# A change to a kernel

A Trainium2 kernel in Tile. Each change is traced through the code before it is run; then its result is given, and at the end why.

## The inputs

From the reference program:

~~~python
D_MODEL = 1024
BATCH = 1
SEQ = 256
DEPTH = 4
DEC_BATCH = 1
DEC_SEQ = 64
PAST_LEN = 256
CHUNK = 64
N_MIXERS = 3
N_RET = (DEPTH + 2) // 3
N_POOL = (DEPTH + 1) // 3
N_ATT = DEPTH // 3
D_FF = 2816
EPS = 1e-6
RET_HEADS = 4
RET_DK = D_MODEL // RET_HEADS
RET_DV = 2 * D_MODEL // RET_HEADS
ROPE_BASE = 10000.0
POOL_WINDOWS = (2, 4, 8, 16)
POOL_GROUPS = 4
POOL_GC = D_MODEL // POOL_GROUPS
POOL_BUF = 15
ATT_HEADS = 16
ATT_HD = D_MODEL // ATT_HEADS
LEFT_CHUNKS = 8
BAND_ROWS = LEFT_CHUNKS * CHUNK
REL_MIN = -(CHUNK - 1)
REL_MAX = 256
REL_SIZE = REL_MAX - REL_MIN + 1
NEG_INF = -1e30
kernel_name = 'hybrid_streaming_encoder_step'
F32 = jnp.float32
_drawn_inputs = setup_inputs
def setup_inputs(seed: int = 0) -> dict:
    key = jax.random.key(seed)
    ks = jax.random.split(key, 26)
    def nrm(k, shape, scale):
        return jax.random.normal(k, shape, F32) * scale
    wc = min(BAND_ROWS, PAST_LEN)
    d = D_MODEL
    return {
        'x_prompt': nrm(ks[0], (BATCH, SEQ, d), 1.0),
        'x_sample': nrm(ks[1], (DEC_BATCH, DEC_SEQ, d), 1.0),
        'c_prompt': nrm(ks[2], (BATCH, d), 1.0),
        'c_sample': nrm(ks[3], (DEC_BATCH, d), 1.0),
        'state_ret': nrm(ks[4], (N_RET, DEC_BATCH, RET_HEADS, RET_DK, RET_DV), 0.5),
        'state_pool': nrm(ks[5], (N_POOL, DEC_BATCH, POOL_BUF, d), 1.0),
        'cache_att_k': nrm(ks[6], (N_ATT, DEC_BATCH, wc, ATT_HEADS, ATT_HD), 1.0),
        'cache_att_v': nrm(ks[7], (N_ATT, DEC_BATCH, wc, ATT_HEADS, ATT_HD), 1.0),
        'norm_g': 1.0 + nrm(ks[8], (DEPTH, 3, d), 0.02),
        'ada_w': nrm(ks[9], (DEPTH, d, 9 * d), 0.5 * d ** -0.5),
        'ada_b': nrm(ks[10], (DEPTH, 9 * d), 0.02),
        'ffn1_w_in': nrm(ks[11], (DEPTH, d, 2 * D_FF), d ** -0.5),
        'ffn1_w_out': nrm(ks[12], (DEPTH, D_FF, d), D_FF ** -0.5),
        'ffn2_w_in': nrm(ks[13], (DEPTH, d, 2 * D_FF), d ** -0.5),
        'ffn2_w_out': nrm(ks[14], (DEPTH, D_FF, d), D_FF ** -0.5),
        'ret_w_in': nrm(ks[15], (N_RET, d, 6 * d), d ** -0.5),
        'ret_w_out': nrm(ks[16], (N_RET, 2 * d, d), (2 * d) ** -0.5),
        'ret_gn_g': 1.0 + nrm(ks[17], (N_RET, RET_HEADS, RET_DV), 0.02),
        'pool_w': nrm(ks[18], (N_POOL, POOL_GROUPS, POOL_GC, POOL_GC), POOL_GC ** -0.5),
        'pool_b': nrm(ks[19], (N_POOL, d), 0.02),
        'pool_scale': 1.0 + nrm(ks[20], (N_POOL, d), 0.02),
        'att_w_qkv': nrm(ks[21], (N_ATT, d, 3 * d), d ** -0.5),
        'att_w_o': nrm(ks[22], (N_ATT, d, d), d ** -0.5),
        'att_q_g': 1.0 + nrm(ks[23], (N_ATT, ATT_HD), 0.02),
        'att_k_g': 1.0 + nrm(ks[24], (N_ATT, ATT_HD), 0.02),
        'att_rel_bias': nrm(ks[25], (N_ATT, ATT_HEADS, REL_SIZE), 0.5),
    }
def setup_inputs(seed=0):
    import zlib
    import numpy as np
    out = dict(_drawn_inputs(seed))
    spreads = {}
    factors = {'cache_att_k': 2.8, 'ret_gn_g': 8.0, 'pool_b': 4.746, 'pool_scale': 8.0, 'att_q_g': 8.0}
    for name, (base, spread) in spreads.items():
        noise = np.random.default_rng([zlib.crc32(name.encode()), seed]).standard_normal(out[name].shape)
        drawn = base * np.exp(spread * noise) if base else spread * noise
        out[name] = __import__('jax').numpy.asarray(drawn.astype(out[name].dtype))
    for name, factor in factors.items():
        out[name] = (out[name] * factor).astype(out[name].dtype)
    return out
~~~

## The kernel

This version passes the check below. Parts that the changes do not touch are left out, as marked.

~~~python
import heapq
from collections import deque
from contextlib import ExitStack
import numpy as np
import concourse.bass as bass
import concourse.tile as tile
from concourse import mybir
from concourse._compat import with_exitstack
F32 = mybir.dt.float32
F32R = mybir.dt.float32r
I32 = mybir.dt.int32
AF = mybir.ActivationFunctionType
ALU = mybir.AluOpType
AX = mybir.AxisListType
PSUM = bass.MemoryType.PSUM
P = 128
D = 1024
KT = D // P
NP_, NS = 256, 64
NT = NP_ + NS
SEQS = ((0, NP_), (NP_, NT))
TOKT = ((0, 128), (128, 256), (256, 320))
NB = NT + 2
# ... lines 24 to 26 left out
FT = DFF // P
EPS = 1e-6
RH, RDK, RDV = 4, 256, 512
WINDOWS = (2, 4, 8, 16)
NBUF = 15
NPAIR = 8
HD = 64
REL_MIN, REL_MAX = -63, 256
NEG = -1e30
GAMMA = [1.0 - 2.0 ** (-5.0 - h) for h in range(RH)]
# ... lines 37 to 46 stand in the diff
def sub_tiles(kind, layer):
    j = layer // 3
    out = []
    if kind in ("ffn1", "ffn2"):
        wi, wo = kind + "_w_in", kind + "_w_out"
        for m in range(FT):
            for kt in range(KT):
                out.append((wi, layer, kt, m * P))
                out.append((wi, layer, kt, DFF + m * P))
        for m in range(KT):
            for kt in range(FT):
                out.append((wo, layer, kt, m * P))
    elif kind == "ret":
        for h in range(RH):
            for base, n, w in ((0, 2, RDK), (D, 2, RDK), (2 * D, 4, RDV), (4 * D, 4, RDV)):
# ... lines 62 to 68 stand in the diff
                for m in range(2):
                    out.append(("pool_w", (j, g), kt, m * P))
    else:
        for hp, part in att_columns():
# ... lines 73 to 89 stand in the diff
        starts.append(n)
        n += len(sub_tiles(kind, layer)) // 8
    return starts, n
def ada_plan(subs):
    starts, total = chunk_starts(subs)
    due, room = {}, [0.0] * total
    for n, (kind, layer) in enumerate(subs):
        w_in = {"ffn1": 44, "ffn2": 44, "ret": 48, "att": 24, "pool": 0}[kind]
        due[3 * n + 2] = starts[n] + w_in
        if n + 1 < len(subs):
# ... lines 100 to 102 left out
        for c in range(size):
            if 3 <= c < size - 2:
                room[starts[n] + c] = (ROOM_IN if c < w_in else ROOM_OUT)[kind[:3]]
# ... lines 106 to 117 left out
    at = 1.0
    for i, v in enumerate(on_pe):
        rest = min((due[u] - 2 - at) / (KT / PE_STEP * (k + 1)) for k, u in enumerate(on_pe[i:]))
        for kt in range(0, KT, PE_STEP):
            plan.setdefault(int(at), []).append(("a", v, kt))
            at += max(0.0, rest)
    return plan
def ada_layout(subs):
    return {v: what for todo in ada_plan(subs).values() for what, v, _ in todo} | {0: "a", 1: "a"}
class Consts:
    def __init__(self):
        self.at, self.parts, self.n = {}, [], 0
    def add(self, name, a):
        a = np.asarray(a, np.float32).reshape(P, -1)
        self.at[name] = (self.n, self.n + a.shape[1])
        self.parts.append(a)
        self.n += a.shape[1]
def constants():
# ... lines 136 to 142 left out
    own = (np.arange(P) >= NP_ - NPOOL + P) & (np.arange(P) < NT - NPOOL + P)
# ... lines 144 to 146 left out
def tables():
    c = Consts()
    half = RDK // 2
    inv = np.float32(10000.0) ** (-np.arange(half, dtype=np.float32) / np.float32(half))
    ang = np.arange(NT, dtype=np.float32)[None, :] * inv.astype(np.float32)[:, None]
# ... lines 152 to 161 left out
    c.add("qdec", np.broadcast_to(g ** (np.arange(NS) + 1.0)[None, None, :], (P, RH, NS)))
    return c
def windows():
    out = np.zeros((P, 4, 448))
    for g, w in enumerate(WINDOWS):
# ... lines 167 to 171 left out
        for i in range(NS):
# ... lines 173 to 176 left out
            out[first + NT + 1, g, c] = min(i + 1, w) / w - 1.0
    return out.astype(np.float32)
CONSTS, TABLES = constants(), tables()
class Stream:
    def __init__(self, k, subs):
        self.k, self.nc = k, k.nc
        self.plan = ada_plan(subs)
        _, self.total = chunk_starts(subs)
        self.units = [("a", 1, kt) for kt in range(KT)]
        self.units += [("a", 0, kt) for kt in range(6)] + [("m", 0)] + [("a", 0, kt) for kt in range(6, 8)]
        self.units += [("m", c) for c in range(1, min(AHEAD, self.total))]
        for n in range(self.total):
            todo = self.plan.get(n, [])
            if n + AHEAD < self.total:
                self.units.append(("m", n + AHEAD))
            self.units += [("a", v, i + kt) for what, v, i in todo if what == "a" for kt in range(PE_STEP)]
# ... lines 193 to 196 left out
        self.chunk, self.pos = -1, 8
        for _ in range(NRAW):
            self.load()
    def load(self):
        if self.next_load >= len(self.units):
            return
        u = self.units[self.next_load]
        self.next_load += 1
        t = self.k.raw.tile([P, 1024], F32, tag="raw", name="raw")
        src = self.k.wmain[u[1]] if u[0] == "m" else self.k.wada[u[1], u[2]]
        self.nc.sync.dma_start(out=t, in_=src)
        self.loaded.append((u, t))
# ... lines 209 to 218 left out
    def split_lo(self, c):
        if c < self.total:
            hi, t = self.split_t[c]
            lo = self.k.split.tile([P, 1024], F32R, tag="lo", name="lo")
            self.nc.vector.tensor_tensor(out=lo, in0=t, in1=hi.bitcast(F32), op=ALU.subtract)
            self.load()
            self.split_t[c][1] = lo
    def next_tile(self):
        return self.next_tiles(1)
    def next_tiles(self, n):
        if self.pos == 8:
            self.split_t.pop(self.chunk, None)
            self.chunk += 1
            self.pos = 0
            self.split_hi(self.chunk + AHEAD)
            self.k.tick()
            for what, v, i in self.plan.get(self.chunk, []):
# ... lines 236 to 243 stand in the diff
        hi, lo = self.split_t[self.chunk]
        s = slice(self.pos * P, (self.pos + n) * P)
        self.pos += n
        return hi[:, s], lo[:, s]
class Kernel:
    def __init__(self, ctx, tc, a, subs):
        self.tc, self.nc, self.a = tc, tc.nc, a
        self.subs = subs
# ... lines 252 to 258 stand in the diff
        self.mod = ctx.enter_context(tc.tile_pool(name="mod", bufs=4))
        self.small = ctx.enter_context(tc.tile_pool(name="small", bufs=2))
        self.twin = ctx.enter_context(tc.tile_pool(name="twin", bufs=NTWIN))
        self.wide = ctx.enter_context(tc.tile_pool(name="wide", bufs=NWIDE))
        self.mm = ctx.enter_context(tc.tile_pool(name="mm", bufs=2, space=PSUM))
        self.wk = ctx.enter_context(tc.tile_pool(name="wk", bufs=3, space=PSUM))
        self.adap = ctx.enter_context(tc.tile_pool(name="adap", bufs=1, space=PSUM))
        def load(name, shape):
            t = one.tile(shape, F32, tag=name, name=name)
            self.nc.sync.dma_start(out=t, in_=a[name])
# ... lines 269 to 274 stand in the diff
        cst = load("cst", [P, CONSTS.n])
# ... lines 276 to 281 stand in the diff
                lo, hi = TABLES.at[name]
                ap = tab[:, lo:hi]
                return ap.rearrange("p (a b) -> p a b", b=dims[1]) if dims else ap
            self.cos, self.sin = const("cos"), const("sin")
# ... lines 286 to 292 stand in the diff
        self.rx = one.tile([P, NPOOL], F32, tag="rx", name="rx")
        self.acc = one.tile([P, 384], F32, tag="acc", name="acc")
        self.cpad = one.tile([P, KT, 32], F32, tag="cpad", name="cpad")
        nc.vector.memset(self.rx, 1.0)
        nc.vector.memset(self.acc, 0.0)
        nc.vector.memset(self.cpad, 0.0)
        self.modv = {}
        self.ada_ps = None
    def mm3(self, out, hi, lo, xh, xl, start, stop):
        t = self.nc.tensor
        t.matmul(out=out, lhsT=hi, rhs=xh, start=start, stop=False)
# ... lines 304 to 318 stand in the diff
        return self.wide.tile([P, NT], F32, tag="wide", name=name)
    def parts(self, src):
        t = self.twins("part", F32R)
        hi, lo = t[:, 0, 0:NT], t[:, 1, 0:NT]
        self.nc.scalar.activation(out=hi, in_=src, func=AF.Copy)
        self.nc.vector.tensor_tensor(out=lo, in0=src, in1=hi.bitcast(F32), op=ALU.subtract)
        return hi, lo
    def parts_later(self, src, done):
        t = self.twins("part", F32R)
        hi, lo = t[:, 0, 0:NT], t[:, 1, 0:NT]
# ... lines 329 to 332 left out
        self.at(1, rest)
# ... lines 334 to 346 left out
    def at(self, delay, f):
        self.queued += 1
        heapq.heappush(self.queue, (self.now + delay, self.queued, f))
    def after_norm(self, delay, f):
        self.at(max(delay, self.rx_at - self.now), f)
    def tick(self):
        self.now += 1
        while self.queue and self.queue[0][0] <= self.now:
# ... lines 355 to 358 left out
    def ada_pe(self, v, kts):
        nc = self.nc
        for kt in kts:
            if kt == 0:
                self.ada_ps = self.adap.tile([P, 256], F32, tag="ada", name="ada")
            t = self.stream.take(("a", v, kt))
# ... lines 365 to 367 left out
            self.stream.load()
        if kts[-1] == KT - 1:
            tr = self.small.tile([P, KT, 32], F32, tag="adat", name="adat", bufs=1)
# ... lines 371 to 373 left out
    def ada_dve(self, v, i):
# ... lines 375 to 377 left out
        t = self.stream.take(("d", v, i))
        for s in range(2):
            nc.vector.scalar_tensor_tensor(out=self.junk, in0=t, scalar=1.0, in1=self.cb[:, s], op0=ALU.mult,
                                           op1=ALU.mult, accum_out=self.modv[v][:, i, s:s + 1])
        self.stream.load()
        if i == KT - 1:
            self.ada_end(v, self.modv[v], self.modv[v])
    def ada_end(self, v, o, src):
# ... lines 386 to 389 left out
        kind = self.subs[n][0]
# ... lines 391 to 396 left out
    def operand_hi(self, n, t):
        g = self.modv[3 * n + 1]
        for s, (b, e) in enumerate(SEQS):
            self.nc.scalar.activation(out=self.xh[:, t, b:e], in_=self.x[:, t, b:e], func=AF.Copy,
                                      scale=g[:, t, s:s + 1])
    def operand_lo(self, n, t):
        g = self.modv[3 * n + 1]
        for s, (b, e) in enumerate(SEQS):
# ... lines 405 to 407 left out
    def square(self, t):
        sq = self.acc if t == 0 else self.single("sq")
        self.nc.scalar.activation(out=sq[:, 0:NT], in_=self.x[:, t, :], func=AF.Square)
        return sq
    def add_square(self, t, sq):
        if t:
            self.nc.vector.tensor_tensor(out=self.acc[:, 0:NT], in0=self.acc[:, 0:NT], in1=sq[:, 0:NT], op=ALU.add)
    def shift_columns(self, n):
        nc = self.nc
        b = self.modv[3 * n]
        nc.scalar.activation(out=self.xh[:, :, NT:NB], in_=b, func=AF.Copy)
        nc.vector.tensor_tensor(out=self.xl[:, :, NT:NB], in0=b, in1=self.xh[:, :, NT:NB].bitcast(F32), op=ALU.subtract)
    def rstd(self, cols):
        ps = self.wk.tile([P, 512], F32, tag="wk", name="stat")
        for k, (b, e) in enumerate(cols):
            self.nc.tensor.matmul(out=ps[:, k:k + 1], lhsT=self.acc[:, b:e], rhs=self.ones, start=True, stop=True)
        m = self.small.tile([P, 3], F32, tag="m3", name="m3")
        self.nc.vector.tensor_scalar(out=m, in0=ps[:, 0:3], scalar1=1.0 / D, scalar2=EPS, op0=ALU.mult, op1=ALU.add)
        return self.rsqrt(m, 3)
    def begin(self):
        nc = self.nc
        st = {}
        def stat():
            st["y"] = self.rstd(tuple((P * k, P * k + P) for k in range(3)))
        def spread():
            y = st["y"]
            ps = self.wk.tile([P, 512], F32, tag="wk", name="rps")
            for k, (b, e) in enumerate(TOKT):
# ... lines 436 to 444 stand in the diff
        g = self.modv[3 * n + 2] if gain is None else gain
        for s, (b, e) in enumerate(SEQS):
            nc.vector.scalar_tensor_tensor(out=self.x[:, m, b:e], in0=ps[:, b:e], scalar=g[:, m, s:s + 1],
                                           in1=self.x[:, m, b:e], op0=ALU.mult, op1=ALU.add)
        self.after_residual(n, m)
    def after_residual(self, n, m):
        if n + 1 == len(self.subs):
            self.nc.scalar.dma_start(out=self.a["yt"][:, m], in_=self.x[:, m])
            return
        self.operand_hi(n + 1, m)
# ... lines 455 to 458 left out
        self.unfinished = rest
        if m == KT - 1:
            self.finish_operand()
        else:
            self.at(1, self.finish_operand)
    def finish_operand(self):
        f, self.unfinished = self.unfinished, None
        if f is not None:
            f()
    def project(self, ps, ncol=NB):
        for kt in range(KT):
            hi, lo = self.stream.next_tile()
# ... lines 471 to 475 left out
                                     in1=self.rx[:, None, 0:NB].to_broadcast([P, n, NB]), op=ALU.mult)
        return [t[:, i] for i in range(n)]
    def shifted(self, t, func=AF.Identity):
        for s, (b, e) in enumerate(SEQS):
            self.nc.scalar.activation(out=t[:, b:e], in_=t[:, b:e], func=func, bias=t[:, NT + s:NT + s + 1])
        return t
    def ffn(self, n):
        nc = self.nc
        hid = []
        def evac(ps):
# ... lines 486 to 492 stand in the diff
        self.begin()
        for m in range(FT):
            ps = self.banks()
            for kt in range(KT):
                for i in range(2):
                    hi, lo = self.stream.next_tile()
                    self.mm3(ps[:, i, 0:NB], hi, lo, self.xh[:, kt, 0:NB], self.xl[:, kt, 0:NB], kt == 0, kt == KT - 1)
            self.after_norm(1, lambda ps=ps: evac(ps))
        for m in range(KT):
            po = self.bank()
            for kt in range(FT):
                hi, lo = self.stream.next_tile()
                if m == 0 and kt == 0:
                    if n + 1 < len(self.subs):
                        self.shift_columns(n + 1)
                if kt >= len(hid):
                    self.flush()
                h, l = hid[kt]
                self.mm3(po[:, 0:NT], hi, lo, h, l, kt == 0, kt == FT - 1)
            self.residual(n, m, po)
    def retention(self, n, layer):
        nc, a, j = self.nc, self.a, layer // 3
        with self.tc.tile_pool(name=f"ret{n}", bufs=2) as rp:
            y1 = [None] * (4 * RH)
# ... lines 517 to 523 stand in the diff
        vt = rp.tile([P, 3, RDV], F32, tag="vt", name="vt", bufs=1)
        kd = rp.tile([P, 3, RDK], F32, tag="kd", name="kd", bufs=1)
        sd = rp.tile([P, 448], F32, tag="sd", name="sd", bufs=1)
        qd = rp.tile([P, 2, NS], F32, tag="qd", name="qd", bufs=1)
        mv = self.small.tile([P, 3, 2], F32, tag="mv", name="mv")
        def wk():
            return self.wk.tile([P, 512], F32, tag="wk", name="wk")
        def linear(ps, dst):
            dst += [self.shifted(t) for t in self.normed(ps)]
        def gated(ps):
            g.extend(self.shifted(t, AF.Silu) for t in self.normed(ps))
        def rotate(z):
            z0, z1 = (t[:, 0:NT] for t in z)
            r = self.twins("rot")
            r0, r1 = r[:, 0, 0:NT], r[:, 1, 0:NT]
# ... lines 539 to 548 left out
        def k_rows(ts):
            ps = wk()
            for i, t in enumerate(ts):
                b, e = TOKT[t]
                for d in range(2):
                    nc.tensor.transpose(out=ps[0:e - b, 256 * i + P * d:256 * i + P * d + P], in_=k[d][:, b:e],
                                        identity=self.ident)
            for i, t in enumerate(ts):
                for b, e, o in halves(t):
                    nc.scalar.activation(out=kd[o:o + e, t, :], in_=ps[b:e, 256 * i:256 * i + 256], func=AF.Copy,
                                         scale=self.kdec[b:e, h, t:t + 1])
        def v_rows(t):
            b, e = TOKT[t]
            ps = wk()
            for i in range(4):
                nc.tensor.transpose(out=ps[0:e - b, P * i:P * i + P], in_=v[i][:, b:e], identity=self.ident)
            for b, e, o in halves(t):
                nc.scalar.activation(out=vt[o:o + e, t, :], in_=ps[b:e, :], func=AF.Copy)
        def scores():
            ps = wk()
# ... lines 569 to 576 left out
            for d in range(2):
                nc.vector.tensor_tensor(out=qd[:, d], in0=q[d][:, NP_:NT], in1=self.qdec[:, h, :], op=ALU.mult)
        def attend(t):
            if t == 0:
                nc.vector.memset(mv, 1.0)
            r = TOKT[t][1] - TOKT[t][0]
            ps = wk()
            pairs = (((sd[:, 0:128], vt[:, 0]),), ((sd[:, 128:256], vt[:, 0]), (sd[:, 256:384], vt[:, 1])),
                     ((qd[:, 0], s0[:, 0]), (qd[:, 1], s0[:, 1]), (sd[0:NS, 384:448], vt[0:NS, 2])))[t]
            for i, (w, x) in enumerate(pairs):
                nc.tensor.matmul(out=ps[0:r, :], lhsT=w, rhs=x, start=i == 0, stop=i == len(pairs) - 1)
            o.append(ps)
            st = self.small.tile([P, 6], F32, tag="bn", name="bn")
            nc.vector.bn_stats(out=st[0:r], in_=ps[0:r, :])
            nc.vector.bn_aggr(out=mv[0:r, t, :], in_=st[0:r])
        def group_norm():
# ... lines 593 to 597 left out
            for t, (b, e) in enumerate(TOKT):
                r = e - b
                u = rp.tile([P, RDV], F32, tag="on", name="on", bufs=3)
# ... lines 601 to 603 left out
        def gate(i):
            ps = wk()
            for t, (b, e) in enumerate(TOKT):
                nc.tensor.transpose(out=ps[:, b:e], in_=on[t][0:e - b, P * i:P * i + P],
                                    identity=self.ident[0:e - b, 0:e - b])
            c = 16 * j + 4 * h + i
            y = self.single("y")
            nc.vector.scalar_tensor_tensor(out=y, in0=ps[:, 0:NT], scalar=self.vecs[:, c:c + 1], in1=g[i][:, 0:NT],
                                           op0=ALU.mult, op1=ALU.mult)
            y1[4 * h + i] = self.parts(y)
        def state_prompt(d):
            ps = wk()
            for t in range(2):
                nc.tensor.matmul(out=ps, lhsT=kd[:, t, P * d:P * d + P], rhs=vt[:, t], start=t == 0, stop=t == 1)
            st = rp.tile([P, RDV], F32, tag="st", name="st", bufs=3)
            nc.scalar.activation(out=st, in_=ps, func=AF.Copy)
            nc.gpsimd.dma_start(out=a["ret_p"][j, h, d], in_=st)
        def state_sample():
            ps = [wk(), wk()]
# ... lines 623 to 625 left out
            for d in range(2):
                st = rp.tile([P, RDV], F32, tag="st", name="st", bufs=3)
                nc.vector.scalar_tensor_tensor(out=st, in0=s0[:, d], scalar=float(GAMMA[h] ** 64), in1=ps[d],
                                               op0=ALU.mult, op1=ALU.add)
                nc.gpsimd.dma_start(out=a["ret_s"][j, h, d], in_=st)
        def columns(f):
            ps = self.banks()
            for i in range(2):
                self.project(ps[:, i])
            self.after_norm(1, lambda: f(ps))
        s0 = None
# ... lines 637 to 673 stand in the diff
            if kt == nk - 1:
                self.residual(n, m, ps[m])
    def pooling(self, n, layer):
        nc, a = self.nc, self.a
        v = nc.vector
        cols = ((0, P), (P, 2 * P), (NPOOL - P, NPOOL))
        with self.tc.tile_pool(name=f"pool{n}", bufs=1) as pp:
            def one(name, shape):
                return pp.tile(shape, F32, tag=name, name=name)
            g, b = self.modv[3 * n + 1], self.modv[3 * n]
            win = one("win", [P, 4, 448])
            nc.gpsimd.dma_start(out=win, in_=a["win"])
            buf = one("buf", [P, KT, 16])
            nc.gpsimd.dma_start(out=buf, in_=a["buf"])
            nc.scalar.activation(out=self.xh[:, :, NB:NPOOL], in_=buf, func=AF.Copy)
            v.tensor_tensor(out=self.xl[:, :, NB:NPOOL], in0=buf, in1=self.xh[:, :, NB:NPOOL].bitcast(F32),
                            op=ALU.subtract)
            gain, add = one("gain", [P, KT, 2]), one("add", [P, KT, 2])
            rows = one("rows", [P, KT, 2, NBUF])
            for s, (_, e) in enumerate(SEQS):
                v.tensor_tensor(out=gain[:, :, s], in0=self.modv[3 * n + 2][:, :, s], in1=self.vecs[:, 40:48],
                                op=ALU.mult)
# ... lines 696 to 705 stand in the diff
                        c = 4 * q + 2 * i + kt
                        for t, (c0, c1) in enumerate(cols):
                            self.mm3(ps[t, q][:, 256 * i:256 * i + 256], self.xh[:, c, c0:c1], self.xl[:, c, c0:c1],
                                     hi, lo, kt == 0, kt == 1)
                if q == 0:
                    y = self.rstd(cols)
                    v.tensor_tensor(out=y[:, 2:3], in0=y[:, 2:3], in1=self.own, op=ALU.mult)
                    v.tensor_tensor(out=y[:, 2:3], in0=y[:, 2:3], in1=self.rest, op=ALU.add)
                    for m in range(KT):
                        for s, (c0, c1) in enumerate(SEQS):
                            nc.gpsimd.tensor_scalar(out=self.x[:, m, c0:c1], in0=self.x[:, m, c0:c1],
                                                    scalar1=add[:, m, s:s + 1], scalar2=None, op0=ALU.add)
            if n + 1 < len(self.subs):
                self.shift_columns(n + 1)
            for t in range(3):
                nc.scalar.activation(out=u[t][:, 0:512], in_=ps[t, 0], func=AF.Copy, scale=y[:, t:t + 1])
# ... lines 722 to 728 stand in the diff
                self.residual(n, m, po, gain)
            rp = self.wk.tile([P, 512], F32, tag="wk", name="rps")
            for t, (c0, c1) in enumerate(TOKT):
                o = c0 - cols[t][0]
                nc.tensor.matmul(out=rp[:, c0:c1], lhsT=y[:, t:t + 1].to_broadcast([P, P]),
                                 rhs=self.ident[:, o:o + c1 - c0], start=True, stop=True)
            full = [P, KT, NBUF]
            for s, (_, e) in enumerate(SEQS):
                r = rows[:, :, s]
                v.tensor_tensor(out=r, in0=r, in1=rp[:, None, e - NBUF:e].to_broadcast(full), op=ALU.mult)
                v.tensor_tensor(out=r, in0=r, in1=g[:, :, s:s + 1].to_broadcast(full), op=ALU.mult)
                v.tensor_tensor(out=r, in0=r, in1=b[:, :, s:s + 1].to_broadcast(full), op=ALU.add)
            nc.gpsimd.dma_start(out=a["pool_o"], in_=rows)
    def attention(self, n, layer):
# ... lines 743 to 753 stand in the diff
        fb, fs, ck, cv, vt, pr, pt = (None,) * 7
        z = {}
        def start():
            nonlocal fb, fs, ck, cv, vt, pr, pt
            fb = ap.tile([P, 2, 384], F32, tag="fb", name="fb")
            nc.gpsimd.dma_start(out=fb, in_=a["fb"][:, hp])
            nc.gpsimd.memset(fb[0:64, :, 320:384], NEG)
            fs = ap.tile([P, NT], F32, tag="fs", name="fs")
            nc.gpsimd.dma_start(out=fs, in_=a["fs"][:, hp])
# ... lines 763 to 770 stand in the diff
            nc.gpsimd.dma_start(out=cv, in_=a["cv"][:, :, P * hp:P * hp + P])
        def wk():
            return self.wk.tile([P, 512], F32, tag="wk", name="wk")
        def linear(ps, names):
            sq = self.twins("sq") if names == "qk" else None
            for i, (t, name) in enumerate(zip(self.normed(ps), names)):
                z[name] = self.shifted(t)[:, 0:NT]
                if name == "v":
                    nc.gpsimd.dma_start(out=a["v_o"][hp], in_=z[name])
                else:
                    z[name + "2"] = sq[:, i]
                    nc.scalar.activation(out=z[name + "2"][:, 0:NT], in_=z[name], func=AF.Square)
        def stats():
            ps = wk()
            for i, s in enumerate(("q2", "k2")):
                for t, (b, e) in enumerate(TOKT):
                    c = 6 * i + 2 * t
                    for o in ((0,) if e - b == P else (0, 64)):
                        nc.tensor.matmul(out=ps[o:o + e - b, c:c + 2], lhsT=z[s][:, b:e], rhs=self.blk,
                                         start=True, stop=True)
            m = self.small.tile([P, 12], F32, tag="m12", name="m12")
            ts(out=m, in0=ps[:, 0:12], scalar1=1.0 / HD, scalar2=EPS, op0=ALU.mult, op1=ALU.add)
            y = z["y"] = self.rsqrt(m, 12)
            rq = z["rq"] = self.small.tile([P, 6], F32, tag="rq", name="rq")
            ts(out=rq, in0=y[:, 0:6], scalar1=HD ** -0.5, scalar2=None, op0=ALU.mult)
        def v_rows():
            ps = wk()
            for t, (b, e) in enumerate(TOKT):
# ... lines 799 to 804 stand in the diff
                r = e - b
                w = z["y"][0:r, 6 + 2 * t:8 + 2 * t]
                for i in range(2):
                    nc.tensor.matmul(out=ps[64 * i:64 * i + 64, b:e], lhsT=w[:, i:i + 1].to_broadcast([r, 64]),
                                     rhs=self.ident[0:r, 0:r], start=True, stop=True)
            t = self.twins("keys")
            kn, kq = t[:, 0, 0:NT], t[:, 1, 0:NT]
            nc.vector.scalar_tensor_tensor(out=kn, in0=z["k"], scalar=self.vecs[:, 49:50], in1=ps[:, 0:NT],
                                           op0=ALU.mult, op1=ALU.mult)
            ts(out=kq, in0=kn, scalar1=self.vecs[:, 48:49], scalar2=None, op0=ALU.mult)
            nc.gpsimd.dma_start(out=a["k_o"][hp], in_=kn)
            z["kq"] = kq
            ts(out=ck, in0=ck, scalar1=self.vecs[:, 48:49], scalar2=None, op0=ALU.mult)
        def softmax(parts):
# ... lines 819 to 821 left out
            for i, p in enumerate(parts):
# ... lines 823 to 825 left out
            for i, p in enumerate(parts):
# ... lines 827 to 829 left out
        def prompt_scores():
            q, k = z["q"], z["kq"]
            parts = []
            for e in range(2):
                ps = wk()
# ... lines 835 to 837 left out
                for t, (b, f) in enumerate(((0, 128), (128, 384))):
                    p = pr[:, 384 * e + b:384 * e + f]
# ... lines 840 to 842 left out
        def sample_scores():
            ps = wk()
# ... lines 845 to 849 left out
            p = pr[:, 768:1088]
            for e in range(2):
                r = slice(64 * e, 64 * e + 64)
                scored(p[r], ps[r, 0:NT], z["rq"][r, 4 + e:5 + e], fs[r])
            softmax([p])
        def turn(e):
            ps = wk()
            src = [pr[:, c:min(c + P, 1088)] for c in range(384 * e, min(384 * e + 384, 1088), P)]
            for i, p in enumerate(src):
                r = p.shape[1]
                nc.tensor.transpose(out=ps[0:r, P * i:P * i + P], in_=p, identity=self.ident)
            if e < 2:
                nc.scalar.activation(out=pt[e], in_=ps[:, 0:384], func=AF.Copy)
            else:
                nc.scalar.activation(out=pt[e][:, 0:256], in_=ps[:, 0:256], func=AF.Copy)
                nc.scalar.activation(out=pt[e][0:NS, 256:384], in_=ps[0:NS, 256:384], func=AF.Copy)
        def values():
            ps = wk()
            for e in range(2):
                r = slice(64 * e, 64 * e + 64)
                s = pt[2].rearrange("p (t x) -> p t x", t=3)[:, :, 64 * e:64 * e + 64]
                for out, pairs in ((ps[r, 0:128], ((vt[:, 0, r], pt[e][:, 0:128]),)),
                                   (ps[r, 128:256], ((vt[:, 0, r], pt[e][:, 128:256]), (vt[:, 1, r], pt[e][:, 256:384]))),
                                   (ps[r, 256:320], ((cv[:, 0, r], s[:, 0]), (cv[:, 1, r], s[:, 1]),
                                                     (vt[0:NS, 2, r], s[0:NS, 2])))):
# ... lines 875 to 880 stand in the diff
                self.project(ps[:, i])
            self.after_norm(1, lambda: linear(ps, names))
# ... lines 883 to 899 stand in the diff
    k.ada_pe(1, range(KT))
    for t in range(KT):
        k.operand_hi(0, t)
        k.operand_lo(0, t)
    k.ada_pe(0, range(0, 6))
    k.stream.split_hi(0)
    k.stream.split_lo(0)
    k.ada_pe(0, range(6, 8))
    k.shift_columns(0)
    for c in range(1, AHEAD):
# ... lines 910 to 917 stand in the diff
        elif kind == "ret":
            k.retention(n, layer)
        elif kind == "pool":
            k.pooling(n, layer)
        else:
            k.attention(n, layer)
@with_exitstack
def kernel_body(ctx, tc, a, subs=SUBS):
    with tc.manual_schedule():
        build(ctx, tc, a, subs)
def feature_major(v, n):
    return np.ascontiguousarray(np.asarray(v).reshape(n, KT, P).transpose(2, 0, 1))
def lay_out(inputs, subs=SUBS):
    i = {k: np.asarray(v) for k, v in inputs.items()}
    f = np.float32
    tiles = [t for kind, layer in subs for t in sub_tiles(kind, layer)]
    wmain = np.empty((len(tiles) // 8, P, 8, P), f)
    for n, (w, j, kt, col) in enumerate(tiles):
        wmain[n // 8, :, n % 8] = i[w][j][kt * P:(kt + 1) * P, col:col + P]
    wmain = wmain.reshape(-1, P, 1024)
    nv = 3 * len(subs)
    wada = np.empty((nv, KT, P, 1024), f)
    layout = ada_layout(subs)
    for v in range(nv):
        w = i["ada_w"][v // 9][:, (v % 9) * D:(v % 9 + 1) * D]
        if layout[v] == "a":
            wada[v] = w.reshape(KT, P, KT, 4, 32).transpose(0, 1, 3, 2, 4).reshape(KT, P, 1024)
        else:
            wada[v] = w.reshape(D, KT, P).transpose(1, 2, 0)
# ... lines 947 to 950 left out
    fb = np.stack([rbx[:, p:p + 384][:, ::-1] for p in range(P)], axis=0)
    fs = fb[0:NS, :, 0:NT].reshape(NS, NPAIR, 2, NT)
    qg, kg = i["att_q_g"][0], i["att_k_g"][0]
    vecs = np.concatenate([
        feature_major(i["ret_gn_g"].reshape(4, D), 4).reshape(P, 32),
# ... lines 956 to 959 left out
    return {
        "wmain": wmain, "wada": wada,
        "xt": x.reshape(NT, KT, P).transpose(2, 1, 0),
        "ct": c.reshape(2, KT, P).transpose(2, 1, 0),
        "cb": np.broadcast_to(c[None], (P, 2, D)),
        "norm_gt": feature_major(i["norm_g"].reshape(3 * DEPTH, D), 3 * DEPTH)[..., None],
        "ada_bt": feature_major(i["ada_b"].reshape(9 * DEPTH, D), 9 * DEPTH)[..., None],
# ... lines 967 to 969 left out
        "s0": i["state_ret"][:, 0].reshape(2, RH, 2, P, RDV).transpose(0, 1, 3, 2, 4),
        "win": windows(),
        "buf": np.concatenate([i["state_pool"][0, 0], np.zeros((1, D), f)]).reshape(16, KT, P).transpose(2, 1, 0),
        "ckt": i["cache_att_k"][0, 0].reshape(NP_, NPAIR, P).transpose(2, 1, 0),
        "cv": i["cache_att_v"][0, 0].reshape(2, P, D).transpose(1, 0, 2),
        "fb": fb.reshape(P, NPAIR, 2, 384),
        "fs": fs.transpose(2, 0, 1, 3).reshape(P, NPAIR, NT),
    }
OUTS = {
    "yt": (P, KT, NT),
    "ret_p": (2, RH, 2, P, RDV),
    "ret_s": (2, RH, 2, P, RDV),
    "pool_o": (P, KT, 2, NBUF),
    "k_o": (NPAIR, P, NT),
    "v_o": (NPAIR, P, NT),
}
def kernel(**inputs):
# ... lines 987 to 1000 left out
    y = got["yt"].transpose(2, 1, 0).reshape(NT, D)
    ko = got["k_o"].transpose(2, 0, 1).reshape(NT, 16, HD)
    vo = got["v_o"].transpose(2, 0, 1).reshape(NT, 16, HD)
    pool = got["pool_o"].transpose(2, 3, 1, 0).reshape(2, NBUF, D)
    c = np.ascontiguousarray
    return (c(y[None, :NP_]), c(y[None, NP_:]),
            got["ret_p"].reshape(2, 1, RH, RDK, RDV), got["ret_s"].reshape(2, 1, RH, RDK, RDV),
            c(pool[None, 0:1]), c(pool[None, 1:2]),
            c(ko[None, None, :NP_]), c(vo[None, None, :NP_]), c(ko[None, None, NP_:]), c(vo[None, None, NP_:]))
~~~

## The check

Each version is built for the chip and then run in the instruction-level simulator with its race detector on. The run must end, and the outputs must be finite and agree with the reference within bounds. A version can fail by a data race, a semaphore race, a deadlock, NaN or inf, wrong values, a read of memory that it has not written, or a refusal by the build. The simulator fills memory that was never written with NaN and refuses most reads of bytes that still belong to an earlier tile. Tile gives a tile its slot at its first write; tiles of one tag take their slots in the order in which the code first writes them, while other ready work may be reordered; a deadlock over slots is found when the kernel is built. The race detector takes semaphore waits and drains, with what follows from them, as order. Queue order serves between TensorE's matmuls and transposes, except in the row-tile case below; on another engine it does not order a compute instruction's write after an earlier compute instruction's read, whatever the distance. It also counts as data races, when nothing orders them, two engines on one PSUM bank and 32-partition quadrant, reads included; two matmuls from different row tiles of one tiling mode into one bank and quadrant; and two Pool instructions in which different Q7 cores both read or both write the same 16 partitions, the cores being counted from each operand's start partition. A wait on an engine's compute instruction covers its earlier compute instructions. Most reads of SBUF or PSUM bytes last written under another tensor's name are refused, padding included.

## Change 1, to the kernel above

~~~diff
--- before.py
+++ after.py
@@ -37,10 +37,19 @@
 SUBS = []
 for _i in range(DEPTH):
     SUBS += [("ffn1", _i), (("ret", "pool", "att")[_i % 3], _i), ("ffn2", _i)]
-PE_STEP=1
-ROOM_IN = {"ffn": 0.4, "ret": 0.1, "poo": 0.0, "att": 0.0}
-ROOM_OUT = {"ffn": 0.6, "ret": 0.4, "poo": 0.0, "att": 0.3}
+PE_STEP = 1
+ROOM_IN = {"ffn": 0.4, "ret": 0.2, "poo": 0.0, "att": 0.0}
+ROOM_OUT = {"ffn": 0.6, "ret": 0.5, "poo": 0.0, "att": 0.3}
 AHEAD = 3
+STAT_AT = 5
+SPREAD_AT = 8
+RET_DELAYS = (7, 8, 8, 4, 5, 8, 13, 2, 18, 14, 2, 20)
+ATT_EARLY = (4,)
+RET_EARLY = (9,)
+ATT_DELAYS = (3, 6, 8, 10, 12, 13, 13, 15)
+ATT_GAP = 3
+ATT_LATE = 3
+V_DELAY = 5
 NRAW = 6
 NTWIN, NWIDE = 24, 2
 NSPLIT = AHEAD + 1
@@ -62,7 +71,7 @@
                 for m in range(n):
                     for kt in range(KT):
                         out.append(("ret_w_in", j, kt, base + h * w + m * P))
-        out += [("ret_w_out", j, kt, m * P) for m, kt in out_order(4 * RH, 12)]
+        out += [("ret_w_out", j, kt, m * P) for m, kt in out_order(4 * RH, RET_EARLY)]
     elif kind == "pool":
         for g in range(4):
             for kt in range(2):
@@ -73,17 +82,17 @@
             for base in ((0, D), (2 * D,))[part]:
                 for kt in range(KT):
                     out.append(("att_w_qkv", j, kt, base + hp * P))
-        out += [("att_w_o", j, kt, m * P) for m, kt in out_order(NPAIR, 6)]
+        out += [("att_w_o", j, kt, m * P) for m, kt in out_order(NPAIR, ATT_EARLY)]
     return out
 def out_order(nk, early):
-    out = [(m, kt) for kts in (range(early), range(early, nk)) for m in range(4) for kt in kts]
+    cuts = (0, *early, nk)
+    out = [(m, kt) for a, b in zip(cuts, cuts[1:]) for m in range(4) for kt in range(a, b)]
     return out + [(m, kt) for m in range(4, KT) for kt in range(nk)]
 def att_columns():
-    late = (NPAIR - 3, NPAIR - 2, NPAIR - 1)
     out = [(0, 0), (1, 0), (0, 1), (1, 1)]
     for hp in range(2, NPAIR):
-        out += [(hp, 0)] if hp in late else [(hp, 0), (hp, 1)]
-    return out + [(hp, 1) for hp in late]
+        out += [(hp, 0)] if hp >= ATT_LATE else [(hp, 0), (hp, 1)]
+    return out + [(hp, 1) for hp in range(ATT_LATE, NPAIR)]
 def chunk_starts(subs):
     starts, n = [], 0
     for kind, layer in subs:
@@ -236,8 +245,8 @@
                 if what == "a":
                     self.k.ada_pe(v, range(i, i + PE_STEP))
         elif self.pos == 4:
+            self.split_lo(self.chunk + AHEAD)
             self.k.tick()
-            self.split_lo(self.chunk + AHEAD)
             for what, v, i in self.plan.get(self.chunk, []):
                 if what == "d":
                     self.k.ada_dve(v, i)
@@ -252,7 +261,7 @@
         self.wmain, self.wada = a["wmain"], a["wada"]
         self.now, self.queued, self.queue = 0, 0, []
         self.rx_at = 0
-        self.unfinished, self.half = None, None
+        self.unfinished = None
         one = self.one = ctx.enter_context(tc.tile_pool(name="one", bufs=1))
         self.raw = ctx.enter_context(tc.tile_pool(name="raw", bufs=NRAW))
         self.split = ctx.enter_context(tc.tile_pool(name="split", bufs=NSPLIT))
@@ -269,6 +278,7 @@
             return t
         nc = self.nc
         self.ct = load("ct", [P, KT, 2])
+        self.stream = Stream(self, subs)
         self.x = load("xt", [P, KT, NT])
         self.norm_g = load("norm_gt", [P, 3 * DEPTH, KT, 1])
         self.ada_b = load("ada_bt", [P, 9 * DEPTH, KT, 1])
@@ -276,6 +286,8 @@
         self.ident, self.blk, self.ones = cst[:, 0:P], cst[:, P:P + 2], cst[:, P + 2:P + 3]
         self.own, self.rest = cst[:, P + 3:P + 4], cst[:, P + 4:P + 5]
         def load_late():
+            self.cb = load("cb", [P, 2, D])
+            self.at(6, lambda: nc.scalar.activation(out=self.cb, in_=self.cb, func=AF.Silu))
             tab = load("tab", [P, TABLES.n])
             self.vecs = load("vecs", [P, 52])
             def const(name, *dims):
@@ -286,7 +298,6 @@
             self.dec, self.kdec = const("dec", RH, 256), const("kdec", RH, 3)
             self.qdec = const("qdec", RH, NS)
         self.load_late = load_late
-        self.cb = one.tile([P, 2, D], F32, tag="cb", name="cb")
         self.junk = one.tile([P, D], F32, tag="junk", name="junk")
         self.xh = one.tile([P, KT, NPOOL], F32R, tag="xh", name="xh")
         self.xl = one.tile([P, KT, NPOOL], F32R, tag="xl", name="xl")
@@ -304,15 +315,12 @@
         t.matmul(out=out, lhsT=hi, rhs=xl, start=False, stop=False)
         t.matmul(out=out, lhsT=lo, rhs=xh, start=False, stop=stop)
     def banks(self):
-        self.half = None
         return self.mm.tile([P, 2, 512], F32, tag="mm", name="mm")
     def bank(self):
-        if self.half is None:
-            t = self.banks()
-            self.half = t[:, 1]
-            return t[:, 0]
-        t, self.half = self.half, None
-        return t
+        return self.banks()[:, 0]
+    def four_banks(self):
+        t = (self.banks(), self.banks())
+        return [t[i % 2][:, i // 2] for i in range(4)]
     def twins(self, name, dt=F32, n=2):
         return self.twin.tile([P, n, NB], dt, tag="twin", name=name)
     def single(self, name):
@@ -436,9 +444,9 @@
                 nc.tensor.matmul(out=ps[:, b:e], lhsT=y[:, k:k + 1].to_broadcast([P, P]), rhs=self.ident[:, 0:e - b],
                                  start=True, stop=True)
             nc.vector.tensor_copy(out=self.rx[:, 0:NT], in_=ps[:, 0:NT])
-        self.at(5, stat)
-        self.at(8, spread)
-        self.rx_at = self.now + 8
+        self.at(STAT_AT, stat)
+        self.at(SPREAD_AT, spread)
+        self.rx_at = self.now + SPREAD_AT
     def residual(self, n, m, ps, gain=None):
         nc = self.nc
         self.finish_operand()
@@ -486,7 +494,7 @@
             g, u = self.normed(ps)
             self.shifted(g, AF.Silu)
             self.shifted(u)
-            self.at(1, lambda: combine(g[:, 0:NT], u[:, 0:NT]))
+            self.at(2, lambda: combine(g[:, 0:NT], u[:, 0:NT]))
         def combine(g, u):
             nc.vector.tensor_tensor(out=u, in0=u, in1=g, op=ALU.mult)
             self.parts_later(u, hid.append)
@@ -517,7 +525,7 @@
             self.begin()
             for h in range(RH):
                 self.retention_head(rp, j, h, y1)
-            self.out_projection(n, 4 * RH, 12, y1)
+            self.out_projection(n, 4 * RH, RET_EARLY, y1)
     def retention_head(self, rp, j, h, y1):
         nc, a = self.nc, self.a
         q, k, v, g, o, on = [], [], [], [], [], []
@@ -637,37 +645,37 @@
         def load_state():
             nonlocal s0
             s0 = rp.tile([P, 2, RDV], F32, tag="s0", name="s0", bufs=1)
-            nc.gpsimd.dma_start(out=s0, in_=a["s0"][j, h])
+            (nc.gpsimd if h else nc.sync).dma_start(out=s0, in_=a["s0"][j, h])
         self.at(12, load_state)
         for z in (q, k):
             columns(lambda ps, z=z: linear(ps, z))
             self.after_norm(1, lambda z=z: rotate(z))
-        self.at(7, lambda: k_rows((0, 1)))
-        self.at(8, scores)
-        self.at(9, lambda: k_rows((2,)))
+        self.at(RET_DELAYS[0], lambda: k_rows((0, 1)))
+        self.at(RET_DELAYS[1], scores)
+        self.at(RET_DELAYS[2], lambda: k_rows((2,)))
         for _ in range(2):
             columns(lambda ps: linear(ps, v))
         for t in range(3):
-            self.at(4 + t, lambda t=t: v_rows(t))
-            self.at(7 + t, lambda t=t: attend(t))
-        self.at(9, group_norm)
+            self.at(RET_DELAYS[3] + t, lambda t=t: v_rows(t))
+            self.at(RET_DELAYS[4] + t, lambda t=t: attend(t))
+        self.at(RET_DELAYS[5], group_norm)
         last = h == RH - 1
         for i in range(4):
-            self.at(13 + (1 if last else 2) * i, lambda i=i: gate(i))
+            self.at(RET_DELAYS[6] + (1 if last else RET_DELAYS[7]) * i, lambda i=i: gate(i))
         for d in range(2):
-            self.at(18 + d if last else 14 + 2 * d, lambda d=d: state_prompt(d))
-        self.at(20, state_sample)
+            self.at(RET_DELAYS[8] + d if last else RET_DELAYS[9] + RET_DELAYS[10] * d, lambda d=d: state_prompt(d))
+        self.at(RET_DELAYS[11], state_sample)
         for _ in range(2):
             columns(gated)
     def out_projection(self, n, nk, early, operands):
-        ps = {}
+        ps = dict(enumerate(self.four_banks()))
         for i, (m, kt) in enumerate(out_order(nk, early)):
             hi, lo = self.stream.next_tile()
             if i == 0 and n + 1 < len(self.subs):
                 self.shift_columns(n + 1)
             if operands[kt] is None:
                 self.flush()
-            if kt == 0:
+            if kt == 0 and m >= 4:
                 ps[m] = self.bank()
             h, l = operands[kt]
             self.mm3(ps[m][:, 0:NT], hi, lo, h, l, kt == 0, kt == nk - 1)
@@ -696,10 +704,11 @@
                 v.tensor_tensor(out=add[:, :, s], in0=gain[:, :, s], in1=self.vecs[:, 32:40], op=ALU.mult)
                 nc.scalar.activation(out=rows[:, :, s], in_=self.x[:, :, e - NBUF:e], func=AF.Copy)
             u = [one(f"u{t}", [P, D]) for t in range(3)]
-            ps = {}
+            four = self.four_banks()
+            ps = {(t, 0): four[t] for t in range(3)} | {(0, 1): four[3]}
             for q in range(2):
-                for t in range(3):
-                    ps[t, q] = (self.wk.tile([P, 512], F32, tag="wk", name="pm") if q == 1 and t else self.bank())
+                if q == 1:
+                    ps |= {(t, 1): self.wk.tile([P, 512], F32, tag="wk", name="pm") for t in (1, 2)}
                 for i in range(2):
                     for kt in range(2):
                         hi, lo = self.stream.next_tiles(2)
@@ -722,7 +731,7 @@
             for t in range(3):
                 v.tensor_scalar(out=u[t][:, 512:D], in0=ps[t, 1], scalar1=y[:, t:t + 1], scalar2=None, op0=ALU.mult)
             for m in range(KT):
-                po = self.bank()
+                po = self.wk.tile([P, 512], F32, tag="wk", name="pw") if m % 2 else self.bank()
                 for t, (w0, w1, b0, b1) in enumerate(((0, 256, 0, 256), (256, 384, 128, 256), (384, 448, 256, 320))):
                     nc.tensor.matmul(out=po[:, b0:b1], lhsT=u[t][:, P * m:P * m + P], rhs=win[:, m // 2, w0:w1],
                                      start=t != 1, stop=t != 0)
@@ -743,11 +752,12 @@
         nc, a = self.nc, self.a
         with self.tc.tile_pool(name=f"att{n}", bufs=2) as ap:
             o1 = [None] * NPAIR
+            self.chain = 0
             self.begin()
             pairs = [self.attention_pair(ap, hp, o1) for hp in range(NPAIR)]
             for hp, part in att_columns():
                 pairs[hp][part]()
-            self.out_projection(n, NPAIR, 6, o1)
+            self.out_projection(n, NPAIR, ATT_EARLY, o1)
     def attention_pair(self, ap, hp, o1):
         nc, a = self.nc, self.a
         ts = nc.vector.tensor_scalar
@@ -763,8 +773,8 @@
             ck = ap.tile([P, NP_], F32, tag="ck", name="ck")
             nc.gpsimd.dma_start(out=ck, in_=a["ckt"][:, hp])
             vt = ap.tile([P, 3, P], F32, tag="vt", name="vt")
-            pr = ap.tile([P, 1088], F32, tag="pr", name="pr")
-            pt = [ap.tile([P, 384], F32, tag=f"pt{e}", name="pt", bufs=1) for e in range(3)]
+            pr = ap.tile([P, 1152], F32, tag="pr", name="pr")
+            pt = [pr[:, 384 * e:384 * e + 384] for e in range(3)]
         def old_values():
             nonlocal cv
             cv = ap.tile([P, 2, P], F32, tag="cv", name="cv")
@@ -799,6 +809,7 @@
                 nc.tensor.transpose(out=ps[0:e - b, P * t:P * t + P], in_=z["v"][:, b:e], identity=self.ident)
             nc.scalar.activation(out=vt[:, 0:2].rearrange("p a b -> p (a b)"), in_=ps[:, 0:256], func=AF.Copy)
             nc.scalar.activation(out=vt[0:NS, 2], in_=ps[0:NS, 256:384], func=AF.Copy)
+            meet()
         def keys():
             ps = wk()
             for t, (b, e) in enumerate(TOKT):
@@ -875,6 +886,10 @@
                     for i, (w, x) in enumerate(pairs):
                         nc.tensor.matmul(out=out, lhsT=w, rhs=x, start=i == 0, stop=i == len(pairs) - 1)
             o1[hp] = self.parts(ps[:, 0:NT])
+        def meet():
+            z["met"] = z.get("met", 0) + 1
+            if z["met"] == 2:
+                self.at(1, values)
         def columns(names):
             ps = self.banks()[:, 0:len(names)]
             for i in range(len(names)):
@@ -883,17 +898,18 @@
         def first():
             start()
             columns("qk")
-            for delay, f in ((4, stats), (7, keys), (9, prompt_scores), (10, sample_scores), (11, old_values), (13, lambda: turn(0)),
-                             (14, lambda: turn(1)), (15, lambda: turn(2)), (17, values)):
-                self.at(delay, f)
+            self.chain = max(self.now, self.rx_at - 1, self.chain + ATT_GAP)
+            steps = (stats, keys, prompt_scores, sample_scores, lambda: turn(0), lambda: turn(1), lambda: turn(2), meet)
+            self.at(self.chain - self.now + 6, old_values)
+            for delay, f in zip(ATT_DELAYS, steps):
+                self.at(self.chain - self.now + delay, f)
         def second():
             columns("v")
-            self.at(5, v_rows)
+            self.at(V_DELAY, v_rows)
         return first, second
 def build(ctx, tc, a, subs=SUBS):
     k = Kernel(ctx, tc, a, subs)
     nc = k.nc
-    k.stream = Stream(k, subs)
     nc.scalar.activation(out=k.cpad[:, :, 0:2], in_=k.ct, func=AF.Silu)
     for t in range(KT):
         k.add_square(t, k.square(t))
@@ -910,8 +926,6 @@
         k.stream.split_hi(c)
         k.stream.split_lo(c)
     k.load_late()
-    nc.gpsimd.dma_start(out=k.cb, in_=a["cb"])
-    nc.scalar.activation(out=k.cb, in_=k.cb, func=AF.Silu)
     for n, (kind, layer) in enumerate(subs):
         if kind in ("ffn1", "ffn2"):
             k.ffn(n)
~~~

### Trace

1. The diff in order.
 - Constants: `ROOM_IN`/`ROOM_OUT` rise for "ret"; `STAT_AT`, `SPREAD_AT`, `RET_DELAYS`, `ATT_DELAYS`, `ATT_GAP = 3`, `ATT_LATE = 3` and `V_DELAY = 5` appear.
 - `sub_tiles`, `out_order`: the early cut becomes a tuple, 9 for retention (was 12) and 4 for attention (was 6).
 - `att_columns`: late pairs become 3..7 (were 5..7).
 - `split_lo` moves before `tick`.
 - `half` is removed; `bank()` takes a whole "mm" tile; `four_banks` takes two.
 - `Stream` is built inside `Kernel.__init__`; `cb` is loaded on sync, with its Silu queued six ticks later.
 - `combine` is delayed by 2 ticks; the s0 DMA for h=0 moves to sync.
 - `out_projection` and pooling use `four_banks`; pooling `po` alternates tags "wk" and "mm".
 - `pr` grows to 1152 columns and `pt[e]` becomes a view of it.
 - `values` is launched by `meet`; delays count from `self.chain`.

2. Layout and order of weights. Both `lay_out` and the kernel use `sub_tiles`, `out_order` and `att_columns`. For nk=8, early=(4,): cuts (0,4,8), so m 0..3 over kt 0..3, then kt 4..7, then m 4..7 whole. That is 64 tiles, each once. `att_columns` gives (0,0),(1,0),(0,1),(1,1),(2,0),(2,1),(3,0)..(7,0),(3,1)..(7,1): 16 entries, each once. The two sides agree.

3. `Stream` moved. It uses `k.raw`, `k.nc`, `k.wmain` and `k.wada`; `self.raw` and `self.wmain` are assigned above the new line. This closes by the order of assignments.

4. `cb`. The load writes it under its own name, and the in-place Silu comes at tick 6 after `load_late`. Does an `ada_dve` read `self.cb` before that? The first "d" entries of the plan come from lines left out, so this stays open, and it would concern values only.

5. `bank` and `four_banks`. "mm" has two slots of two banks each, 4 banks; "wk" has 3 and "ada" 1: 8 in all, unchanged. In `four_banks` i=0..3 gives t[0][:,0], t[1][:,0], t[0][:,1], t[1][:,1]: distinct banks, so one group's start flag does not clear another's bits. The Trainium skill's PSUM page limits a clear to the bank times the quadrants written. In attention's `out_projection` the first tile of t[1] comes after four tiles, by which tick the last `columns` evacuation (one tick later) has been queued and issued. This closes.

6. Pooling `po` on "wk" for odd m. Its q=1 tiles on "wk" (t=1,2) are read by `v.tensor_scalar` before the loop, so they are released earlier in code order. `residual` reads each `po` at once. Closed.

7. `pt` as a view of `pr`. `turn(e)` transposes columns 384e.. into `ps`, then copies back to the same columns. For e=2, `src` is 768:896, 896:1024, 1024:1088; the last copy writes partitions 0:64 of columns 1024:1152. `values` reads `s[0:NS, 2]`, the same partitions. The bytes 1088:1152 are written before being read, under the tag's own tile. The PE read and the later ACT write are a dependency within one tile, which Tile orders. The aliasing itself is sound.

8. Does the longer life of `pr` fit its slots? Formerly `pr` ended at `turn(2)`; now `values` reads it through `pt`. `ap` is opened with `bufs=2` and `pr` names no `bufs`, so there are two slots. The clock: `next_tiles` ticks at pos 8 and at pos 4, hence once per four tiles. `columns("qk")` takes 16 tiles, 4 ticks; `columns("v")` 8 tiles, 2 ticks. With now=0 at `begin`, `rx_at` is 8.

9. First trips by hand.
 - Pair 0: now 4, chain max(4,7,3)=7; `prompt_scores` at 15, `meet` at 22. Its second part ends at 10, `v_rows` at 15; `values` at 23.
 - Pair 1: now 8, chain 10; scores 18, `meet` 25, `values` 26.
 - Pair 2: after (0,1) and (1,1) now is 12, then 16; chain 16; scores 24, after `values(0)` at 23. `v_rows` at 23, `meet` at 31, `values` at 32.
 These fit two slots.

10. Middle trips, the late pairs.
 - Pair 3: first ends at 22, chain 22, scores 30 (pair 1's slot is free since 26).
 - Pair 4: 26, scores 34 (pair 2's slot is free since 32).
 - Pair 5: 30, scores 38.
 - Pairs 6 and 7 end at 34 and 38.
 - Second of pair 3: `columns("v")` ends at 40, `v_rows` at 45, second `meet`, so `values(3)` at 46.
 - `values(4)` is at 48.
 At tick 38 both `pr` slots belong to pairs 3 and 4, neither with its last reader issued.

11. Is the wait circular? The first write of `pr` for pair 5 comes from `prompt_scores(5)`, through `p = pr[...]` and the scored step from `ps`. It needs the release of pair 3's `pr`, hence `values(3)`. `values(3)` needs `vt` from `v_rows(3)`, which takes a "wk" tile traced at 45. The `ps` tiles of `prompt_scores(5)` are "wk", two of the three slots, freed only once their scores are moved into `pr`; `sample_scores(5)` at 40 takes another. Tiles of one tag are first written in code order, so "wk" tiles traced after these, `prompt_scores(6)` at 42 and `v_rows(3)` at 45, wait behind them. So even if other ready work is moved ahead, `v_rows(3)` cannot obtain its bank before `pr` of pair 5 is written.

12. Could the old code have had this overlap? There `pr` was done after `turn(2)`, four ticks after `prompt_scores` and more, and did not depend on the v projection; with three late pairs the separate `pt` carried the rest. `cv` shows the same new overlap: `old_values` at chain+6 writes cv(3), cv(4), cv(5) at 28, 32, 36 with two slots, and its only reader is `values`. So `pr` and `cv` both run short.

13. Retention delays reproduce the former literal numbers by position, with the s0 DMA only changing queue for h=0; `combine` one tick later only lengthens twin lives, and `flush` covers a late `hid`. Nothing nearer there.

14. Weighing. The slot cycle on `pr` (and `cv`) does not depend on timing: it follows from the traced order of five late pairs against two buffers, and is found at build time. The `cb` question is open and would show later, in values. The forecast is that the build finds instructions waiting on each other over a slot in the attention layer.

Verdict before the run: it deadlocks (chance of passing: 6 in 100).

### Result

The version deadlocked.

~~~text
DeadlockException: Deadlock detected!
Tile fb_17248 (needed by I-17249, InstDMACopy from kernel.py::769) is waiting for a slot of tag 'fb' (without tag= or offset=, a tile's tag is its name) of pool 'att7' (bufs=2); all of that tag's slots are held by fb_16908, fb_17069.
Tile pr_16916 (needed by I-17388, InstTensorScalarPtr from kernel.py::840) is waiting for a slot of tag 'pr' (without tag= or offset=, a tile's tag is its name) of pool 'att7' (bufs=2); all of that tag's slots are held by pr_16573, pr_16723.
Tile wk_17430 (needed by I-17431, InstMatmult from kernel.py::871) is waiting for a slot of tag 'wk' (without tag= or offset=, a tile's tag is its name) of pool 'wk' (bufs=3); all of that tag's slots are held by wk_17385, wk_17390, wk_17425.
Tile raw_17459 (needed by I-17460, InstDMACopy from kernel.py::216) is waiting for a slot of tag 'raw' (without tag= or offset=, a tile's tag is its name) of pool 'raw' (bufs=6); all of that tag's slots are held by raw_16943, raw_17030, raw_17104, raw_17204, raw_17294, raw_17378.
If the tiles on a line above must be live at the same time, raise bufs= for their tag or give some of them another tag.
  line 1011, in kernel: with tile.TileContext(nc) as tc:
~~~

## Trying a fix

Steps 10 and 11 found this: pr_16916 is pair 5's tile, while pr_16573 and pr_16723 belong to pairs 3 and 4; wk_17430 queues behind it in turn. `ATT_LATE = 3` is at fault; at 5, `prompt_scores(7)` and `values(5)` would still meet at tick 50.

~~~diff
--- before.py
+++ after.py
@@ -49,5 +49,5 @@
 ATT_DELAYS = (3, 6, 8, 10, 12, 13, 13, 15)
 ATT_GAP = 3
-ATT_LATE = 3
+ATT_LATE = 6
 V_DELAY = 5
 NRAW = 6
~~~

With pairs 6 and 7 late, `prompt_scores` of pairs 2 to 7 fall at ticks 24, 30, 36, 42, 48 and 52, after `values` of pairs 0 to 5 at 23, 26, 32, 38, 44 and 50, so two `pr` slots suffice. The `cv` loads of pairs 2 and 7 still wait, but on nothing traced behind them in their queue. No space is added, and the weight order follows `att_columns`. The left-out `flush`, the `cb` timing and later layers remain risks. Chance of passing: 77 in 100.

The patched version passed the check.

The run confirms that the patch cures the slot cycle and passes the check, without added order; it was not run on a chip. It leaves two late pairs where the change wanted five and the original had three, giving up that interleaving. The meeting at tick 50 is only counted, not shown to fail. The pair numbers and the `turn` reading are likely, not printed.

## Why change 1 failed

The deciding rule is that a tile may take a slot only after the last use of its earlier holder, and that tiles of one tag are first written in code order. A cycle of waits that passes through a slot is found when the kernel is built. The order of first writes and the finding at the build come from the check's text.

Before the change, `turn` was the last reader of `pr` and the separate `pt` tiles carried the result, so no `pr` slot waited for the v projection.

On a chip. The build stops while the instructions are being ordered, so no program exists and nothing reaches a chip.

The trace in hindsight. The forecast was right, and steps 10 and 11 decided it; ticks 38, 46 and 48 recount correctly.

Step 11 says "`sample_scores(5)` at 40 takes another". Its tick is 40, but the `wk` waiter in the message is a matmul on the transpose line of `turn`, so the third slot was likely taken before tick 40.

Step 13 says the delays "reproduce the former literal numbers by position". The second `k_rows` has 8 against 9, `attend` 5 against 7, and `group_norm` 8 against 9.

Step 12's `cv` shortage, which step 14 counts in the cycle, is not in the message; the earlier `fb_17248` DMA shares its Pool queue. In the patched version `cv` of pair 7 and `values` of pair 5 both fall at tick 50, the load queued first, and it still builds.

Step 4 rested on left-out lines; the patched version leaves the `cb` lines unchanged and passes, settling that doubt for the check.

To carry over. When a tile's last reader moves behind a later projection and the order of projections changes too, count the most such tiles that are live at once, each from its first write to its own last reader. Compare that with `bufs`, and check whether the reader needs a tag already held by the waiting work.
